# A change to a kernel

A Trainium2 kernel in raw Bass. Each change is traced through the code before it is run; then its result is given, and at the end why.

## The inputs

From the reference program:

~~~python
D_MODEL = 1024
BATCH = 1
SEQ = 256
DEPTH = 2
CHUNK = 64
Q_BLOCK = 128
ROPE_THETA = 10000.0
NORM_EPS = 1e-6
N_EVEN = (DEPTH + 1) // 2
N_ODD = DEPTH // 2
A_HEADS = D_MODEL // 128
A_HEAD_DIM = 64
A_LEFT_CHUNKS = 8
A_BAND = (A_LEFT_CHUNKS + 1) * CHUNK
A_MAX_REL = 256
A_WIDTH = A_HEADS * A_HEAD_DIM
B_HEADS = D_MODEL // 128
B_NOPE_DIM = 64
B_ROPE_DIM = 32
B_V_DIM = 64
B_Q_LORA = D_MODEL // 4
B_KV_LORA = D_MODEL // 8
B_WIDTH = B_HEADS * B_V_DIM
EVEN_IN = 3 * A_WIDTH + B_Q_LORA + B_KV_LORA + B_ROPE_DIM
EVEN_MIX = A_WIDTH + B_WIDTH
C_HEAD_DIM = 64
C_HEADS = D_MODEL // (2 * C_HEAD_DIM)
C_WIDTH = C_HEADS * 2 * C_HEAD_DIM
FF_DENSE = 2816
N_EXPERTS = 8
TOP_K = 2
FF_EXPERT = 3584
kernel_name = "hybrid_chunk_causal_relpos_mla_diffattn_moe"
_drawn_inputs = setup_inputs
def setup_inputs(seed: int = 0) -> dict:
    key = jax.random.key(seed)
    ks = iter(jax.random.split(key, 32))
    f32 = jnp.float32
    def w(shape, fan_in):
        return jax.random.normal(next(ks), shape, f32) * (fan_in ** -0.5)
    def gain(shape):
        return 1.0 + 0.02 * jax.random.normal(next(ks), shape, f32)
    x = jax.random.normal(next(ks), (BATCH, SEQ, D_MODEL), f32)
    offset = jax.random.randint(next(ks), (BATCH, 1), 0, 16, dtype=jnp.int32) * CHUNK
    positions = (offset + jnp.arange(SEQ, dtype=jnp.int32)[None, :]).astype(jnp.int32)
    return {
        "x": x,
        "positions": positions,
        "mix_norm_g": gain((DEPTH, D_MODEL)),
        "ffn_norm_g": gain((DEPTH, D_MODEL)),
        "w_in_even": w((N_EVEN, D_MODEL, EVEN_IN), D_MODEL),
        "rel_bias_a": 0.5 * jax.random.normal(next(ks), (N_EVEN, A_HEADS, 2 * A_MAX_REL + 1), f32),
        "q_norm_b": gain((N_EVEN, B_Q_LORA)),
        "w_uq_b": w((N_EVEN, B_Q_LORA, B_HEADS * (B_NOPE_DIM + B_ROPE_DIM)), B_Q_LORA),
        "kv_norm_b": gain((N_EVEN, B_KV_LORA)),
        "w_ukv_b": w((N_EVEN, B_KV_LORA, B_HEADS * (B_NOPE_DIM + B_V_DIM)), B_KV_LORA),
        "w_out_even": w((N_EVEN, EVEN_MIX, D_MODEL), EVEN_MIX),
        "w_in_odd": w((N_ODD, D_MODEL, 3 * C_WIDTH), D_MODEL),
        "lambda_q1": 0.1 * jax.random.normal(next(ks), (N_ODD, C_HEAD_DIM), f32),
        "lambda_k1": 0.1 * jax.random.normal(next(ks), (N_ODD, C_HEAD_DIM), f32),
        "lambda_q2": 0.1 * jax.random.normal(next(ks), (N_ODD, C_HEAD_DIM), f32),
        "lambda_k2": 0.1 * jax.random.normal(next(ks), (N_ODD, C_HEAD_DIM), f32),
        "subln_g": gain((N_ODD, 2 * C_HEAD_DIM)),
        "w_out_odd": w((N_ODD, C_WIDTH, D_MODEL), C_WIDTH),
        "w_gu_dense": w((N_EVEN, D_MODEL, 2 * FF_DENSE), D_MODEL),
        "w_down_dense": w((N_EVEN, FF_DENSE, D_MODEL), FF_DENSE),
        "w_router": w((N_ODD, D_MODEL, N_EXPERTS), D_MODEL),
        "w_gu_moe": w((N_ODD, N_EXPERTS, D_MODEL, 2 * FF_EXPERT), D_MODEL),
        "w_down_moe": w((N_ODD, N_EXPERTS, FF_EXPERT, D_MODEL), FF_EXPERT),
        "final_norm_g": gain((D_MODEL,)),
    }
def setup_inputs(seed=0):
    import zlib
    import numpy as np
    out = dict(_drawn_inputs(seed))
    spreads = {}
    factors = {'q_norm_b': 6.061, 'lambda_q2': 8.0, 'subln_g': 2.889, 'final_norm_g': 2.889}
    for name, (base, spread) in spreads.items():
        noise = np.random.default_rng([zlib.crc32(name.encode()), seed]).standard_normal(out[name].shape)
        drawn = base * np.exp(spread * noise) if base else spread * noise
        out[name] = __import__('jax').numpy.asarray(drawn.astype(out[name].dtype))
    for name, factor in factors.items():
        out[name] = (out[name] * factor).astype(out[name].dtype)
    return out
~~~

## The kernel

This version passes the check below. Parts that the changes do not touch are left out, as marked.

~~~python
import concourse.bass as bass
from concourse import mybir
from contextlib import ExitStack
import numpy as np
P = 128
D = 1024
S = 256
TT = S // P
KB = D // P
EVEN_IN = 1952
A_HEADS, A_DH, A_REL = 8, 64, 513
B_HEADS, B_NOPE, B_ROPE, B_V = 8, 64, 32, 64
B_QK = B_NOPE + B_ROPE
B_QL, B_KVL = 256, 128
C_HEADS, C_DH, C_DV = 8, 64, 128
FF_DENSE = 2816
# ... lines 17 to 20 left out
B_SCALE = B_QK ** -0.5
C_SCALE = C_DH ** -0.5
LAMBDA_INIT = 0.8 - 0.6 * float(np.exp(-0.3))
CH = 512
MAX_PASS = N_EXP + 3
C_ID, C_TRI, C_ONES, C_IOTA = 0, 128, 256, 384
# ... lines 27 to 29 left out
RAW, SPLIT = 6, 3
T_IN0, T_UQ, T_UKV, T_IN0V, T_OUT0 = 0, 6, 7, 8, 10
T_FFN = 14
N_FULL = FF_DENSE // CH
T_IN1 = T_FFN + 6 * N_FULL + 3
T_OUT1 = T_IN1 + 12
# ... lines 36 to 43 left out
def build(nc, a):
    F, R, I32 = mybir.dt.float32, mybir.dt.float32r, mybir.dt.int32
# ... lines 46 to 58 left out
    with ctx:
        def sb(name, shape, dt=F, where=ctx):
            return where.enter_context(nc.sbuf_tensor(name, shape, dt))
        def sem(name):
            return ctx.enter_context(nc.semaphore(name))
# ... lines 64 to 74 left out
        xn = sb("xn", [P, TT, D])
# ... lines 76 to 80 left out
        minus_half = sb("minus_half", [P, 32])
        ssq = sb("ssq", [P, 32])
        ms = sb("ms", [P, 32])
        rstd = sb("rstd", [P, 32])
# ... lines 85 to 88 left out
        rden = sb("rden", [P, 24, 4])
# ... lines 90 to 92 left out
        ident = consts[:, C_ID:C_ID + P]
# ... lines 94 to 100 left out
        g_sub = small_g[:, B_QL + B_KVL:]
        with ExitStack() as reuse:
            xhi = sb("xhi", [P, KB, S], R, reuse)
            xlo = sb("xlo", [P, KB, S], R, reuse)
# ... lines 105 to 108 left out
        with ExitStack() as reuse:
            proj = sb("proj", [P, TT, EVEN_IN], F, reuse)
# ... lines 111 to 116 left out
            with ExitStack() as again:
                lat = sb("lat", [P, TT, B_QL + B_KVL], F, again)
# ... lines 119 to 123 left out
            probs = [sb(f"probs{i}", [P, 384], F, reuse) for i in range(2)]
# ... lines 125 to 130 left out
        with ExitStack() as reuse:
# ... lines 132 to 139 left out
            diff = [sb(f"diff{i}", [P, 384], F, reuse) for i in range(2)]
            diffT = [sb(f"diffT{i}", [P, 384], F, reuse) for i in range(2)]
# ... lines 142 to 168 left out
        ps = ctx.enter_context(nc.psum_tensor("ps", [P, 8, CH], F))
        s_x = sem("x_loaded")
        s_consts, s_small, s_bias_in, s_lam_in, s_wr_in, s_pos = [sem(n) for n in (
            "consts_loaded", "small_gains_loaded", "bias_loaded", "lambda_loaded", "router_loaded", "positions_loaded")]
        s_gain = [sem(f"gain_loaded{i}") for i in range(2)]
        s_rows, s_gfull, s_gT, s_fr = [sem(n) for n in ("gain_rows_loaded", "gains_transposed", "gains_ready", "constants_rounded")]
        s_raw = [sem(f"raw_loaded{i}") for i in range(RAW)]
        s_hi, s_lo, s_used = sem("hi_ready"), sem("lo_ready"), sem("tile_used")
        full = [sem(f"bank_full{i}") for i in range(8)]
        free = [sem(f"bank_free{i}") for i in range(8)]
        s_sq, s_ms, s_rstd, s_xn = [sem(n) for n in ("squares_summed", "mean_ready", "rstd_ready", "normed")]
        s_hiT, s_loT = sem("left_hi_ready"), sem("left_lo_ready")
        s_dve, s_pool, s_const = sem("vector_step"), sem("pool_step"), sem("exponent_set")
        s_lat, s_rope, s_bias = [sem(n) for n in ("latents_normed", "rotated_b", "bias_masked")]
        s_trig, s_sin, s_lam = sem("angles_ready"), sem("sines_ready"), sem("lambda_terms")
        s_sc, s_nm, s_exp, s_diff = [sem(n) for n in ("scores_full", "maxima_ready", "exponentials_ready", "difference_ready")]
# ... lines 185 to 190 stand in the diff
        s_logT, s_logS = sem("logitsT_full"), sem("logitsT_ready")
        s_wr, s_log, s_dlt, s_ex, s_cho, s_rank, s_order = [sem(n) for n in (
            "router_split", "logits_full", "second_minus_first", "second_exp", "choice_ready", "ranks_full", "passes_ready")]
        s_tok, s_tlo = sem("tokens_hi"), sem("tokens_split")
        m_sel, m_aux, m_auxr, m_x, m_xhi, m_xlo, m_act, m_h, m_t, m_thi, m_tr, m_yhi, m_ylo, m_acc, m_add = [
            sem(n) for n in (
# ... lines 197 to 199 left out
        last_acc, last_add = sem("last_scatter_full"), sem("last_scatter_added")
        s_fin, s_out = sem("final_normed"), sem("stored")
        use, uses, fulls = {}, [0] * 8, [0] * 8
        def plan(key, bank, counted=True):
# ... lines 204 to 206 left out
        def plan_left(stage):
            for g in range(4):
                plan(("left", stage, g), 4 + g % 2, counted=False)
# ... lines 210 to 215 left out
        UNITS0, UNITS = A_HEADS + B_HEADS, A_HEADS + B_HEADS + C_HEADS
# ... lines 217 to 227 left out
        plan_heads("kA", 2)
        plan_columns("in0", 2, 1)
# ... lines 230 to 236 stand in the diff
        before_ffn = list(uses)
        plan_left(3)
        for c in range(6):
            plan_columns("in1", c, c % 2)
            if c == 2:
                plan_heads("qC", 4)
# ... lines 243 to 249 stand in the diff
        before_moe = list(uses)
        def wait_full(eng, key):
            eng.wait_ge(full[use[key][0]], use[key][1] + 1)
        def wait_free(eng, key):
            eng.wait_ge(free[use[key][0]], use[key][2] + 1)
        def bank(key):
            return ps[:, use[key][0], :]
        def spread(ap, shape, axis):
            return ap.unsqueeze(axis).to_broadcast(shape)
        def raw_count(n):
            return 16 * (n // RAW + 1)
        def width_of(n):
            return {0: 1664, 1: 1664, T_UQ: 1536, T_UKV: 1024}.get(n, 2048)
# ... lines 263 to 272 stand in the diff
        @block.sync
        def _(sp):
            for t in range(TT):
                sp.dma_start(h[:, t, :], a["x"][0, t * P:(t + 1) * P, :]).then_inc(s_x, 16)
            def load(n, dst_shape, src):
# ... lines 278 to 280 left out
                dst = raw[n % RAW][:, 0:k * m].rearrange("p (k m) -> p k m", k=k)
                sp.dma_start(dst, src).then_inc(s_raw[n % RAW], 16)
            for i, c in enumerate(IN0_ORDER[:3]):
                width = min(CH, EVEN_IN - c * CH)
# ... lines 285 to 296 left out
            with sp.Fori(1, N_FULL) as j:
                for r in range(6):
                    n = T_FFN + 4 + r
                    sp.wait_ge(s_lo, (j - 1) * 6 + (n - RAW + 1))
                    dst = raw[n % RAW][:, :].rearrange("p (k m) -> p k m", k=4)
                    if r < 4:
                        half, b = r // 2, r % 2
                        src = w_gu[:, 4 * b:4 * b + 4, ds(j * CH + half * FF_DENSE, CH)]
                    else:
                        src = w_dn[:, ds(j * 4 - 4, 4), (r - 4) * CH:(r - 3) * CH]
# ... lines 307 to 309 left out
            for half in range(2):
                at = half * FF_DENSE + N_FULL * CH
# ... lines 312 to 321 left out
            def expert_tiles(first, e):
                def put(i, src):
                    sp.wait_ge(s_lo, first + (i - RAW + 1))
                    n_slot = (T_MOE + i) % RAW
                    dst = raw[n_slot][:, :].rearrange("p (k m) -> p k m", k=4)
# ... lines 327 to 333 left out
                with sp.Fori(1, M_CH) as j:
                    for r in range(6):
                        sp.wait_ge(s_lo, (j - 1) * 6 + first + (4 + r - RAW + 1))
                        n_slot = (T_MOE + 4 + r) % RAW
                        dst = raw[n_slot][:, :].rearrange("p (k m) -> p k m", k=4)
                        src = gu(r // 2, r % 2, j * CH) if r < 4 else dn(j * 4 - 4, r - 4)
# ... lines 340 to 353 left out
        def _(act):
# ... lines 355 to 360 left out
            act.dma_start(small_g[:, B_QL:B_QL + B_KVL],
                          a["kv_norm_b"][0:1, :].to_broadcast([P, B_KVL])).then_inc(s_small, 16)
            act.dma_start(g_sub, a["subln_g"][0:1, :].to_broadcast([P, C_DV])).then_inc(s_small, 16)
# ... lines 364 to 366 left out
            def split(n):
# ... lines 368 to 371 left out
                nc.scalar.activation(whi[n % SPLIT][:, 0:w], raw[n % RAW][:, 0:w], ACT.Copy).then_inc(s_hi, 1)
            def upto(n):
                while done[0] <= n:
                    split(done[0])
                    done[0] += 1
            def squares(k):
# ... lines 378 to 385 stand in the diff
                            col = G_COL[GAIN[stage]] + 2 * g + i
                            last = nc.scalar.activation(xhi[:, 2 * g + i, :], bank(("left", stage, g))[:, i * S:(i + 1) * S],
                                                        ACT.Copy, scale=gT[:, col:col + 1])
                        last.then_inc(s_hiT, 1)
                        continue
                    nc.scalar.activation(xhi[:, 2 * g:2 * g + 2, :], bank(("left", stage, g)).rearrange(
                        "p (k s) -> p k s", k=2), ACT.Copy).then_inc(s_hiT, 1)
            def copy_out(key, dst, src=None, scale=1.0):
                nc.scalar.activation(dst, bank(key) if src is None else src, ACT.Copy,
                                     scale=scale).then_inc(free[use[key][0]], 1)
            def scale_of(k, t):
                return rstd[:, 2 * k + t:2 * k + t + 1]
            def heads_hi(name, dst, groups):
                for g in range(groups):
                    wait_full(act, (name, g))
                    nc.scalar.activation(dst[:, 2 * g:2 * g + 2, :].rearrange("p k s -> p (k s)"), bank((name, g)),
                                         ACT.Copy).then_inc(s_qkhi, 1)
            act.wait_ge(s_consts, 16)
# ... lines 404 to 428 stand in the diff
                copy_out(("in0", 0, t), proj[:, t, 0:CH], scale=scale_of(MIX0, t))
            wait_full(act, "lat0")
            nc.scalar.activation(lhi[:, 0:2, :], bank("lat0").rearrange("p (k s) -> p k s", k=2), ACT.Copy).then_inc(s_hiT, 1)
            wait_full(act, "lat1")
            nc.scalar.activation(lhi[:, 2, :], bank("lat1")[:, 0:S], ACT.Copy).then_inc(s_hiT, 1)
# ... lines 434 to 437 left out
            act.wait_ge(s_used, T_IN0 + 6)
# ... lines 439 to 448 left out
            for c in range(2):
                for t in range(TT):
                    src = bank(("ukv", c, t)).rearrange("p (a b) -> p a b", a=4)
# ... lines 452 to 464 left out
            def exponentials(u):
# ... lines 466 to 468 left out
                if u >= UNITS0 + 2:
                    act.wait_ge(s_diff, u - UNITS0 - 1)
                for m in range(1 if u < UNITS0 else 2):
                    for t, (c0, c1) in enumerate(((0, 128), (128, 384))):
                        col = 2 * m + t
                        src = biased[u % 2][:, c0:c1] if u < A_HEADS else ps[:, 2 * (u % 2) + m, c0:c1]
                        dst = probs[u % 2][:, c0:c1] if u < UNITS0 else probs1[u % 2][:, m, c0:c1]
                        last = nc.scalar.activation(
                            dst, src, ACT.Exp, bias=nmx[:, u, col:col + 1],
                            scale=1.0 if u < A_HEADS else B_SCALE if u < UNITS0 else C_SCALE,
                            accum_out=den[:, u, col:col + 1])
                last.then_inc(s_exp, 1)
            def probs_out(u, dst):
                act.wait_ge(s_ptf, u + 1)
# ... lines 483 to 494 stand in the diff
            upto(T_FFN + 3)
            def silu(j, width):
                for t in range(TT):
                    last = nc.scalar.activation(act_g[:, t, 0:width], ps[:, t, 0:width], ACT.Silu, scale=scale_of(FFN0, t))
                last.then_inc(f_act, 1)
            def hid_hi(j, k=4):
                act.wait_ge(f_t, j + 1)
                nc.scalar.activation(hidhi[:, 0:k, :], ps[:, 4:6, :].rearrange("p b (k s) -> p (b k) s", k=2)[:, 0:k, :],
                                     ACT.Copy).then_inc(f_hhi, 1)
            act.wait_ge(s_used, T_FFN + 2)
            act.wait_ge(s_rstd, RSTD[FFN0])
# ... lines 506 to 535 left out
            nc.scalar.activation(wrhi[:], wr[:], ACT.Copy).then_inc(s_wr, 1)
# ... lines 537 to 539 left out
            act.wait_ge(s_used, T_IN1 + 10)
            act.wait_ge(s_rstd, RSTD[MIX1])
# ... lines 542 to 544 left out
            upto(T_IN1 + 13)
            act.wait_ge(s_used, T_IN1 + 12)
            for t in range(TT):
# ... lines 548 to 568 stand in the diff
            left_hi(5)
            squares(FFN1)
            upto(T_MOE + 2)
            for t in range(TT):
                act.wait_ge(s_xn, t + 1)
                nc.scalar.activation(thi[:, t, :], xn[:, t, :], ACT.Copy).then_inc(s_tok, 1)
            act.wait_ge(s_dlt, 1)
            nc.scalar.activation(rs[:, 5, :], rs[:, 4, :], ACT.Exp).then_inc(s_ex, 1)
            def gathered_hi(p):
                act.wait_ge(m_x, p + 1)
                nc.scalar.activation(xghi[:], ps[:, 6:8, :].rearrange("p b (k s) -> p (b k) s", k=4),
                                     ACT.Copy).then_inc(m_xhi, 1)
            def output_hi(p):
                act.wait_ge(m_auxr, p + 1)
                act.wait_ge(s_used, p * M_TILES + (T_MOE + M_TILES))
                nc.scalar.activation(yhi[:], ps[:, 3:5, :].rearrange("p b n -> p (b n)"), ACT.Copy,
                                     scale=gslot[:, 0:1]).then_inc(m_yhi, 1)
# ... lines 586 to 627 left out
        def _(pool):
            steps = [0]
            def step(i):
                i.then_inc(s_pool, 1)
# ... lines 632 to 648 stand in the diff
                step(pool.tensor_copy(cc[:, :, cols], trig[:, 2, :, 16:48]))
                step(pool.tensor_scalar(ss[:, :, cols], trig[:, 3, :, 16:48], 2.0 * half - 1.0, None, ALU.mult))
            settle()
# ... lines 652 to 661 left out
            for t in range(TT):
                for half in range(2):
                    at = B_NOPE + 16 * half
                    pool.tensor_copy(kB[:, t, :, at:at + 16],
                                     spread(ropeB[:, 2 * half, t, :], [P, B_HEADS, 16], 1)).then_inc(s_rope, 1)
# ... lines 667 to 669 left out
            for t in range(TT):
# ... lines 671 to 675 left out
                pool.tensor_tensor(x1, ropeQ[:, 0, :, :], ropeQ[:, 1, :, :], ALU.subtract).then_inc(s_rope, 1)
                pool.tensor_tensor(x2, ropeQ[:, 2, :, :], ropeQ[:, 3, :, :], ALU.add).then_inc(s_rope, 1)
                pool.wait_ge(s_rope, 4 + 2 * (t + 1))
            rsqrt(3, 2 * FFN0, 2)
            rsqrt(4, 2 * MIX1, 2)
            pool.wait_ge(s_rstd, 4)
            for table in (cc, ss):
# ... lines 683 to 691 stand in the diff
            def step(i):
                i.then_inc(s_dve, 1)
                steps[0] += 1
            def settle():
                dve.wait_ge(s_dve, steps[0])
            def upto(n):
                while done[0] <= n:
                    m = done[0]
                    dve.wait_ge(s_hi, m + 1)
                    w = width_of(m)
                    dve.tensor_tensor(wlo[m % SPLIT][:, 0:w], raw[m % RAW][:, 0:w], whi[m % SPLIT][:, 0:w].bitcast(F),
# ... lines 703 to 709 stand in the diff
                mean(2 * k, 2, D).then_inc(s_ms, 1)
            def norm(k, gains, done_sem):
                dve.wait_ge(s_rstd, RSTD[k])
                dve.wait_ge(s_gain[gains], 16)
# ... lines 714 to 721 stand in the diff
                        for i in range(2):
                            col = G_COL[GAIN[stage]] + 2 * g + i
                            last = dve.scalar_tensor_tensor(xlo[:, 2 * g + i, :], bank(key)[:, i * S:(i + 1) * S], gT[:, col:col + 1],
                                                            xhi[:, 2 * g + i, :].bitcast(F), ALU.mult, ALU.subtract)
                        last.then_inc(s_loT, 1)
                        continue
                    dve.tensor_tensor(xlo[:, 2 * g:2 * g + 2, :], bank(key).rearrange("p (k s) -> p k s", k=2),
                                      xhi[:, 2 * g:2 * g + 2, :].bitcast(F), ALU.subtract).then_inc(s_loT, 1)
            def heads_lo(name, dst, groups, first):
                for g in range(groups):
                    dve.wait_ge(s_qkhi, first + g + 1)
                    dve.tensor_tensor(dst[1][:, 2 * g:2 * g + 2, :].rearrange("p k s -> p (k s)"), bank((name, g)),
                                      dst[0][:, 2 * g:2 * g + 2, :].rearrange("p k s -> p (k s)").bitcast(F),
                                      ALU.subtract).then_inc(free[use[(name, g)][0]], 1)
            def add_columns(stage, c):
                for t in range(TT):
                    part = h[:, t, c * CH:(c + 1) * CH]
# ... lines 739 to 745 stand in the diff
            dve.wait_ge(s_consts, 16)
            dve.wait_ge(s_pos, 16)
            step(dve.tensor_copy(pos_f[:], pos_i[:]))
            settle()
# ... lines 750 to 770 left out
            for t in range(TT):
                for i, (c0, c1) in enumerate(((0, B_QL), (B_QL, B_QL + B_KVL))):
                    col = LAT + 2 * t + i
# ... lines 774 to 783 left out
            for i in range(2):
                last = dve.tensor_tensor_reduce(out=lam_in[:, 2 * i, :], in0=lam_in[:, 2 * i, :], in1=lam_in[:, 2 * i + 1, :],
                                                scale=1.0, scalar=0.0, op0=ALU.mult, op1=ALU.add, accum_out=lam[:, i:i + 1])
# ... lines 787 to 798 left out
            def maxima(u):
                dve.wait_ge(s_sc, u + 1)
                if u < A_HEADS:
                    if u >= 2:
                        dve.wait_ge(s_exp, u - 1)
# ... lines 804 to 809 left out
                for m in range(maps):
                    for t, (c0, c1) in enumerate(((0, 128), (128, 384))):
                        col = 2 * m + t
                        src = biased[u % 2][:, c0:c1] if u < A_HEADS else ps[:, 2 * (u % 2) + m, c0:c1]
                        step(dve.reduce_max(mx[:, u, col:col + 1], src, AX.X))
# ... lines 815 to 835 stand in the diff
            upto(15)
            dve.wait_ge(s_used, T_OUT0 + 4)
            add_columns("out0", 1)
            left_lo(2)
# ... lines 840 to 935 left out
            def difference(u):
                dve.wait_ge(s_exp, u + 1)
# ... lines 938 to 945 left out
                for t, (c0, c1) in enumerate(((0, 128), (128, 384))):
                    last = dve.scalar_tensor_tensor(diff[u % 2][:, c0:c1], probs1[u % 2][:, 0, c0:c1], rden[:, u, t:t + 1],
                                                    scaled2[:, c0:c1], ALU.mult, ALU.subtract)
                last.then_inc(s_diff, 1)
                dve.wait_ge(s_diff, u - UNITS0 + 1)
# ... lines 951 to 975 stand in the diff
            dve.wait_ge(s_used, T_OUT1 + 4)
            add_columns("out1", 1)
            upto(T_MOE)
            left_lo(5)
# ... lines 980 to 982 left out
            for t in range(TT):
                dve.wait_ge(s_tok, t + 1)
                dve.tensor_tensor(tlo[:, t, :], xn[:, t, :], thi[:, t, :].bitcast(F), ALU.subtract).then_inc(s_tlo, 1)
# ... lines 986 to 990 left out
            dve.tensor_copy(logT[:], ps[0:N_EXP, 0, 0:S]).then_inc(s_logS, 1)
# ... lines 992 to 996 left out
            src = logit
# ... lines 998 to 1130 left out
        def _(pe):
            def three(out, left, right, start, stop):
                for i, (l, r) in enumerate(((0, 0), (0, 1), (1, 0))):
                    last = pe.matmul(out, left[l], right[r], start=start and i == 0, stop=stop and i == 2)
                return last
            def tile(n, k, m):
                return [w[n % SPLIT][:, 0:k * m].rearrange("p (k m) -> p k m", k=k) for w in (whi, wlo)]
# ... lines 1138 to 1143 stand in the diff
                        pe.wait_ge(free[b], n)
            def transposes(key, blocks):
                acquire(key)
# ... lines 1147 to 1150 left out
            def left_operand(stage, src, source=None, counts=()):
                for g in range(4):
                    if g % 2 == 0 and counts:
                        pe.wait_ge(source, counts[g // 2])
                    prior = LEFT[stage] - 4 + g - 2
                    if g >= 2:
                        pe.wait_ge(s_loT, prior + 1)
                    key = ("left", stage, g)
# ... lines 1159 to 1170 stand in the diff
                        for k in range(4):
                            kb = 4 * b + k
                            last = three(bank((stage, c, t))[:, 0:width],
                                         [x[:, kb, t * P:(t + 1) * P] for x in (xhi, xlo)],
                                         [x[:, k, :] for x in w], kb == 0, kb == KB - 1)
                    last.then_inc(s_used, 1)
            pe.wait_ge(s_consts, 16)
            pe.wait_ge(s_rows, 32)
            pe.transpose(ps[:, 0, 0:4 * KB], gain_rows[:, :], ident[0:4 * KB, 0:4 * KB]).then_inc(s_gfull, 1)
# ... lines 1180 to 1186 stand in the diff
            transposes("lat1", [lat[:, t, B_QL:B_QL + B_KVL] for t in range(TT)])
            columns("in0", 1, T_IN0 + 4)
            pe.wait_ge(s_loT, 6)
# ... lines 1190 to 1220 left out
            def scores(u):
                if u >= 2:
                    pe.wait_ge(s_exp, u - 1)
                for m in range(1 if u < UNITS0 else 2):
                    if u < A_HEADS:
                        rows = slice(64 * (u % 2), 64 * (u % 2) + 64)
# ... lines 1227 to 1229 left out
                    else:
                        rows = slice(64 * m, 64 * m + 64)
# ... lines 1232 to 1234 left out
                    for t in range(TT):
                        c0, c1 = ((0, 128), (128, 384))[t]
# ... lines 1237 to 1239 left out
                        else:
                            last = three(out, [x[:, t * P:(t + 1) * P] for x in q], [x[:, 0:c1 - c0] for x in k],
                                         t == 0 or not masked, not masked)
                    if masked:
# ... lines 1244 to 1250 stand in the diff
                for i in range(3):
                    last = pe.transpose(ps[:, 4 + u % 2, i * P:(i + 1) * P], src[:, i * P:(i + 1) * P], ident)
# ... lines 1253 to 1266 stand in the diff
            scores(1)
# ... lines 1268 to 1278 stand in the diff
                for t in range(TT):
                    for k in range(kb):
                        last = three(ps[:, b + t, 0:width], [x[:, first + k, t * P:(t + 1) * P] for x in (xhi, xlo)],
                                     [x[:, k, :] for x in w], first + k == 0, first + k == KB - 1)
                last.then_inc(s_used, 1)
            def hid_transposes(j, k=4):
                pe.wait_ge(f_h, j + 1)
                for i in range(k):
                    for t in range(TT):
                        at = (2 * (i % 2) + t) * P
                        last = pe.transpose(ps[:, 4 + i // 2, at:at + P], hid[:, t, i * P:(i + 1) * P], ident)
                last.then_inc(f_t, 1)
            for r in range(4):
                if r < 2:
                    pe.wait_ge(s_loT, LEFT[2] - 2 + 2 * r)
# ... lines 1294 to 1337 left out
            for i in range(4):
                half, t = i // 2, i % 2
                pe.wait_ge(f_add, 4 * LAST + i - 1)
                for k in range(2):
                    last = three(ps[:, 6 + t, :], [x[:, k, t * P:(t + 1) * P] for x in (hidhi, hidlo)],
                                 [x[:, k, half * CH:(half + 1) * CH] for x in w], k == 0, k == 1)
# ... lines 1344 to 1350 stand in the diff
                    for g in range(4):
                        transposes((name, g), [rotated[:, t, k * P:(k + 1) * P]
                                               for k in (2 * g, 2 * g + 1) for t in range(TT)])
            all_read(before_units1)
            scores(UNITS0)
            scores(UNITS0 + 1)
# ... lines 1357 to 1367 stand in the diff
            for k in range(KB):
                last = three(ps[0:N_EXP, 0, 0:S], [wrhi[:, k, :], wrlo[:, k, :]], [x[:, k, :] for x in (xhi, xlo)],
# ... lines 1370 to 1397 left out
            def expert_pass(p, first):
                def ready(i, turns=0):
# ... lines 1400 to 1478 left out
    at = C_FREQ
# ... lines 1480 to 1500 left out
~~~

## The check

Each version is built for the chip and then run in the instruction-level simulator with its race detector on. The run must end, and the outputs must be finite and agree with the reference within bounds. A version can fail by a data race, a semaphore race, a deadlock, NaN or inf, wrong values, a read of memory that it has not written, or a refusal by the build. The simulator fills memory that was never written with NaN and refuses most reads of bytes that still belong to an earlier tile.

## Change 1, to the kernel above

~~~diff
--- before.py
+++ after.py
@@ -185,6 +185,8 @@
         s_ptf, s_pT, s_of, s_mix = [sem(n) for n in ("probsT_full", "probsT_ready", "head_full", "head_out")]
         s_qkhi, s_tab = sem("heads_hi_ready"), sem("tables_scaled")
         s_rot, s_sqc, s_sub = sem("rotated_c"), sem("head_squares"), sem("heads_normed")
+        s_prn = sem("probs_over_sum")
+        c_t, c_hi, c_lo = sem("headT_full"), sem("headT_hi"), sem("headT_lo")
         s_res = sem("residual_added")
         f_act, f_h, f_t, f_hhi, f_ht, f_d, f_add = [sem(n) for n in (
             "ffn_silu", "ffn_hidden", "ffn_hidT_full", "ffn_hidT_hi", "ffn_hidT_ready", "ffn_down_full", "ffn_down_added")]
@@ -230,7 +232,6 @@
         plan_heads("qB", 4)
         plan_heads("kB", 4)
         before_units0 = list(uses)
-        plan_left(1)
         plan_columns("out0", 0, 0)
         plan_columns("out0", 1, 1)
         plan_left(2)
@@ -243,7 +244,6 @@
             if c == 4:
                 plan_heads("kC", 4)
         before_units1 = list(uses)
-        plan_left(4)
         plan_columns("out1", 0, 0)
         plan_columns("out1", 1, 1)
         plan_left(5)
@@ -263,10 +263,10 @@
         MIX0, FFN0, MIX1, FFN1, FINAL = range(5)
         LAT, SUBLN = 10, 16
         SQ = {MIX0: 2, FFN0: 8, MIX1: 10, FFN1: 12, FINAL: 14}
-        LEFT = {0: 4, 1: 10, 2: 14, 3: 18, 4: 22, 5: 26}
+        LEFT = {0: 4, 1: 10, 2: 14, 3: 18, 5: 22}
         GAIN = {0: MIX0, 2: FFN0, 3: MIX1, 5: FFN1}
         G_COL = {MIX0: 0, MIX1: KB, FFN0: 2 * KB, FFN1: 3 * KB}
-        RSTD = {MIX0: 1, FFN0: 3, MIX1: 4, FFN1: 6, FINAL: 7}
+        RSTD = {MIX0: 1, FFN0: 3, MIX1: 4, FFN1: 5 + C_HEADS, FINAL: 6 + C_HEADS}
         LAST = N_FULL
         T_LAST = T_FFN + 6 * N_FULL - 2
         block = ctx.enter_context(nc.Block())
@@ -378,8 +378,8 @@
                 for t in range(TT):
                     nc.scalar.activation(xn[:, t, :], h[:, t, :], ACT.Square,
                                          accum_out=ssq[:, 2 * k + t:2 * k + t + 1]).then_inc(s_sq, 1)
-            def left_hi(stage):
-                for g in range(4):
+            def left_hi(stage, groups=range(4)):
+                for g in groups:
                     wait_full(act, ("left", stage, g))
                     if stage in GAIN:
                         for i in range(2):
@@ -404,25 +404,29 @@
             nc.scalar.activation(ident_r[:], ident, ACT.Copy)
             nc.scalar.activation(mask_r[:], mask, ACT.Copy).then_inc(s_fr, 1)
             act.wait_ge(s_gT, 1)
-            left_hi(0)
+            left_hi(0, (0, 1))
+            upto(0)
+            left_hi(0, (2, 3))
+            upto(1)
             squares(MIX0)
+            upto(3)
+            act.wait_ge(s_used, T_IN0 + 2)
+            act.wait_ge(s_rstd, RSTD[MIX0])
+            for t in range(TT):
+                copy_out(("in0", 3, t), proj[:, t, 1536:EVEN_IN], bank(("in0", 3, t))[:, 0:416], scale_of(MIX0, t))
+            for t in range(TT):
+                wait_free(act, ("in0", 3, t))
+            for t in range(TT):
+                for c0, c1 in ((0, B_QL), (B_QL, B_QL + B_KVL)):
+                    col = LAT + 2 * t + (c0 > 0)
+                    nc.scalar.activation(lat[:, t, c0:c1], proj[:, t, 1536 + c0:1536 + c1], ACT.Square,
+                                         accum_out=ssq[:, col:col + 1]).then_inc(s_sq, 1)
+            upto(4)
             for hd in range(A_HEADS):
                 row = a["rel_bias_a"][0, hd:hd + 1, P + 1:P + 1 + S]
                 act.dma_start(bias[:, hd, :], bass.AP(row.tensor, row.offset, [[1, P], [1, S]])).then_inc(s_bias_in, 16)
             for i, name in enumerate(("lambda_q1", "lambda_k1", "lambda_q2", "lambda_k2")):
                 act.dma_start(lam_in[:, i, :], a[name][0:1, :].to_broadcast([P, C_DH])).then_inc(s_lam_in, 16)
-            upto(3)
-            act.wait_ge(s_used, T_IN0 + 2)
-            act.wait_ge(s_rstd, RSTD[MIX0])
-            for t in range(TT):
-                copy_out(("in0", 3, t), proj[:, t, 1536:EVEN_IN], bank(("in0", 3, t))[:, 0:416], scale_of(MIX0, t))
-            for t in range(TT):
-                wait_free(act, ("in0", 3, t))
-            for t in range(TT):
-                for c0, c1 in ((0, B_QL), (B_QL, B_QL + B_KVL)):
-                    col = LAT + 2 * t + (c0 > 0)
-                    nc.scalar.activation(lat[:, t, c0:c1], proj[:, t, 1536 + c0:1536 + c1], ACT.Square,
-                                         accum_out=ssq[:, col:col + 1]).then_inc(s_sq, 1)
             upto(5)
             act.wait_ge(s_used, T_IN0 + 4)
             for t in range(TT):
@@ -483,12 +487,19 @@
                 if u >= 2:
                     act.wait_ge(s_of, u - 1)
                 nc.scalar.activation(dst[u % 2][:, :], ps[:, 4 + u % 2, 0:384], ACT.Copy).then_inc(s_pT, 1)
+            def left1_hi(groups):
+                for g in groups:
+                    act.wait_ge(s_mix, 4 * g + 4)
+                    nc.scalar.activation(xhi[:, 2 * g:2 * g + 2, :].rearrange("p k s -> p (k s)"),
+                                         xn[:, g // 2, g % 2 * CH:(g % 2 + 1) * CH], ACT.Copy).then_inc(s_hiT, 1)
             exponentials(0)
             for u in range(UNITS0):
                 if u + 1 < UNITS0:
                     exponentials(u + 1)
                 probs_out(u, probsT)
-            left_hi(1)
+                if u == UNITS0 - 2:
+                    left1_hi((0, 1, 2))
+            left1_hi((3,))
             upto(15)
             left_hi(2)
             squares(FFN0)
@@ -548,21 +559,28 @@
                 copy_out(("in1", 5, t), vC[:, t, CH:2 * CH], scale=scale_of(MIX1, t))
             upto(T_OUT1 + 2)
             exponentials(UNITS0)
-            for u in range(UNITS0, UNITS):
+            for i in range(C_HEADS + 1):
+                u = UNITS0 + i
                 if u + 1 < UNITS:
                     exponentials(u + 1)
-                probs_out(u, diffT)
-                for v in ([u - 1] if u > UNITS0 else []) + ([u] if u == UNITS - 1 else []):
-                    act.wait_ge(s_mix, v + 1)
-                    if v > UNITS0:
-                        act.wait_ge(s_sqc, v - UNITS0)
+                if u < UNITS:
+                    probs_out(u, diffT)
+                if i:
+                    hd = i - 1
+                    act.wait_ge(s_mix, u)
+                    if hd:
+                        act.wait_ge(s_sqc, hd)
                     for t in range(TT):
-                        hd = v - UNITS0
                         col = SUBLN + C_HEADS * t + hd
                         last = nc.scalar.activation(junk[:, t, :], xn[:, t, hd * C_DV:(hd + 1) * C_DV], ACT.Square,
                                                     accum_out=ssq[:, col:col + 1])
                     last.then_inc(s_sqc, 1)
-            left_hi(4)
+                if i >= 4:
+                    nc.scalar.activation(xhi[:, i - 4, :], ps[:, 6 + (u - 1) % 2, S:2 * S], ACT.Copy).then_inc(c_hi, 1)
+            for i, n in enumerate((2, 1)):
+                act.wait_ge(c_t, i + 1)
+                nc.scalar.activation(xhi[:, C_HEADS - 3 + 2 * i:C_HEADS - 3 + 2 * i + n, :].rearrange("p k s -> p (k s)"),
+                                     ps[:, 4 + i, 0:n * S], ACT.Copy).then_inc(c_hi, 1)
             act.dma_start(gain[0][:], a["ffn_norm_g"][1:2, :].to_broadcast([P, D])).then_inc(s_gain[0], 16)
             act.dma_start(gain[1][:], a["final_norm_g"].rearrange("(a n) -> a n", a=1).to_broadcast([P, D])).then_inc(s_gain[1], 16)
             upto(T_MOE)
@@ -632,17 +650,18 @@
                 steps[0] += 1
             def settle():
                 pool.wait_ge(s_pool, steps[0])
-            def rsqrt(count, c0, n):
+            def rsqrt(count, c0, n, stride=1):
+                cols = slice(c0, c0 + (n - 1) * stride + 1, stride)
                 pool.wait_ge(s_ms, count)
-                pool.tensor_tensor(rstd[:, c0:c0 + n], ms[:, c0:c0 + n], minus_half[:, 0:n], ALU.pow).then_inc(s_rstd, 1)
+                pool.tensor_tensor(rstd[:, cols], ms[:, cols], minus_half[:, 0:n], ALU.pow).then_inc(s_rstd, 1)
             pool.memset(minus_half[:], -0.5).then_inc(s_const, 1)
             pool.wait_ge(s_const, 1)
             rsqrt(1, 0, 2)
+            rsqrt(2, LAT, 4)
             pool.wait_ge(s_bias_in, 16 * A_HEADS)
             pool.wait_ge(s_consts, 16)
             pool.tensor_tensor(bias[0:64, :, 0:64], bias[0:64, :, 0:64],
                                spread(mask[0:64, :], [64, A_HEADS, 64], 1), ALU.add).then_inc(s_bias, 1)
-            rsqrt(2, LAT, 4)
             pool.wait_ge(s_sin, 2)
             for half in range(2):
                 cols = slice(32 * half, 32 * half + 32)
@@ -683,9 +702,10 @@
                 for t in range(TT):
                     pool.tensor_scalar(table[:, t, :], table[:, t, :], rstd[:, 2 * MIX1 + t:2 * MIX1 + t + 1], None,
                                        ALU.mult).then_inc(s_tab, 1)
-            rsqrt(5, SUBLN, 16)
-            rsqrt(6, 2 * FFN1, 2)
-            rsqrt(7, 2 * FINAL, 2)
+            for hd in range(C_HEADS):
+                rsqrt(5 + hd, SUBLN + hd, TT, C_HEADS)
+            rsqrt(5 + C_HEADS, 2 * FFN1, 2)
+            rsqrt(6 + C_HEADS, 2 * FINAL, 2)
         @block.vector
         def _(dve):
             done, steps = [0], [0]
@@ -703,7 +723,8 @@
                                       ALU.subtract).then_inc(s_lo, 1)
                     done[0] += 1
             def mean(c0, n, width, stride=1):
-                return dve.tensor_scalar(ms[:, c0:c0 + n * stride:stride], ssq[:, c0:c0 + n * stride:stride],
+                cols = slice(c0, c0 + (n - 1) * stride + 1, stride)
+                return dve.tensor_scalar(ms[:, cols], ssq[:, cols],
                                          1.0 / width, EPS, ALU.mult, ALU.add)
             def rstd_of(k):
                 dve.wait_ge(s_sq, SQ[k])
@@ -714,8 +735,8 @@
                 for t in range(TT):
                     dve.scalar_tensor_tensor(xn[:, t, :], h[:, t, :], rstd[:, 2 * k + t:2 * k + t + 1], gain[gains][:, :],
                                              ALU.mult, ALU.mult).then_inc(done_sem, 1)
-            def left_lo(stage):
-                for g in range(4):
+            def left_lo(stage, groups=range(4)):
+                for g in groups:
                     dve.wait_ge(s_hiT, LEFT[stage] - 3 + g)
                     key = ("left", stage, g)
                     if stage in GAIN:
@@ -739,7 +760,9 @@
                     dve.tensor_tensor(part, part, bank((stage, c, t)), ALU.add).then_inc(s_res, 1)
             dve.wait_ge(s_gfull, 1)
             dve.tensor_copy(gT[:], ps[:, 0, 0:4 * KB]).then_inc(s_gT, 1)
-            left_lo(0)
+            left_lo(0, (0, 1))
+            upto(0)
+            left_lo(0, (2, 3))
             upto(1)
             rstd_of(MIX0)
             upto(2)
@@ -815,21 +838,34 @@
                 settle()
                 scale = 1.0 if u < A_HEADS else B_SCALE if u < UNITS0 else C_SCALE
                 dve.tensor_scalar(nmx[:, u, 0:2 * maps], mx[:, u, 0:2 * maps], -scale, None, ALU.mult).then_inc(s_nm, 1)
-            def head_out(u):
+            def over_sum(u):
+                dve.wait_ge(s_exp, u + 1)
                 step(dve.reciprocal(rden[:, u, 0:2], den[:, u, 0:2]))
                 settle()
-                dve.wait_ge(s_of, u + 1)
-                for t in range(TT):
-                    last = dve.tensor_scalar(xn[:, t, 64 * u:64 * u + 64], ps[:, 6 + u % 2, 64 * t:64 * t + 64],
-                                             rden[:, u, t:t + 1], None, ALU.mult)
-                last.then_inc(s_mix, 1)
+                for t, (c0, c1) in enumerate(((0, 128), (128, 384))):
+                    last = dve.tensor_scalar(probs[u % 2][:, c0:c1], probs[u % 2][:, c0:c1], rden[:, u, t:t + 1], None, ALU.mult)
+                last.then_inc(s_prn, 1)
+            def left1_lo(groups):
+                for g in groups:
+                    dve.wait_ge(s_hiT, LEFT[1] - 3 + g)
+                    dve.tensor_tensor(xlo[:, 2 * g:2 * g + 2, :].rearrange("p k s -> p (k s)"),
+                                      xn[:, g // 2, g % 2 * CH:(g % 2 + 1) * CH],
+                                      xhi[:, 2 * g:2 * g + 2, :].rearrange("p k s -> p (k s)").bitcast(F),
+                                      ALU.subtract).then_inc(s_loT, 1)
             maxima(0)
             maxima(1)
+            over_sum(0)
             for u in range(UNITS0):
+                if u + 1 < UNITS0:
+                    over_sum(u + 1)
                 if u + 2 < UNITS0:
                     maxima(u + 2)
-                head_out(u)
-            left_lo(1)
+                if u == UNITS0 - 1:
+                    left1_lo((0, 1, 2))
+                dve.wait_ge(s_of, u + 1)
+                rows, at = slice(64 * (u % 2), 64 * (u % 2) + 64), u // 2 % 4 * S
+                dve.tensor_copy(xn[rows, u // 8, at:at + S], ps[rows, 6 + u % 2, 0:S]).then_inc(s_mix, 1)
+            left1_lo((3,))
             upto(13)
             dve.wait_ge(s_used, T_OUT0 + 2)
             add_columns("out0", 0)
@@ -951,25 +987,36 @@
             maxima(UNITS0)
             maxima(UNITS0 + 1)
             difference(UNITS0)
-            for u in range(UNITS0, UNITS):
+            for i in range(C_HEADS + 2):
+                u = UNITS0 + i
                 if u + 1 < UNITS:
                     difference(u + 1)
                 if u + 2 < UNITS:
                     maxima(u + 2)
-                dve.wait_ge(s_of, u + 1)
-                hd = u - UNITS0
-                dve.tensor_copy(xn[:, :, hd * C_DV:(hd + 1) * C_DV],
-                                ps[:, 6 + u % 2, 0:2 * C_DV].rearrange("p (t d) -> p t d", t=TT)).then_inc(s_mix, 1)
-            dve.wait_ge(s_sqc, C_HEADS)
-            mean(SUBLN, 16, C_DV).then_inc(s_ms, 1)
-            dve.wait_ge(s_rstd, 5)
-            for t in range(TT):
-                heads = xn[:, t, :].rearrange("p (a b) -> p a b", a=C_HEADS)
-                scale = spread(rstd[:, SUBLN + 8 * t:SUBLN + 8 * t + 8], [P, C_HEADS, C_DV], 2)
-                step(dve.tensor_tensor(heads, heads, scale, ALU.mult))
-                settle()
-                dve.tensor_tensor(heads, heads, spread(g_sub, [P, C_HEADS, C_DV], 1), ALU.mult).then_inc(s_sub, 1)
-            left_lo(4)
+                if 0 <= i - 2 < C_HEADS:
+                    hd = i - 2
+                    dve.wait_ge(s_rstd, RSTD[MIX1] + 1 + hd)
+                    for t in range(TT):
+                        head = xn[:, t, hd * C_DV:(hd + 1) * C_DV]
+                        col = SUBLN + C_HEADS * t + hd
+                        last = dve.scalar_tensor_tensor(head, head, rstd[:, col:col + 1], g_sub, ALU.mult, ALU.mult)
+                    last.then_inc(s_sub, 1)
+                if u < UNITS:
+                    dve.wait_ge(s_of, u + 1)
+                    dve.tensor_copy(xn[:, :, i * C_DV:(i + 1) * C_DV],
+                                    ps[:, 6 + u % 2, 0:2 * C_DV].rearrange("p (t d) -> p t d", t=TT)).then_inc(s_mix, 1)
+                if 0 <= i - 1 < C_HEADS:
+                    dve.wait_ge(s_sqc, i)
+                    mean(SUBLN + i - 1, TT, C_DV, C_HEADS).then_inc(s_ms, 1)
+                if 0 <= i - 4 < C_HEADS - 3:
+                    dve.wait_ge(c_hi, i - 3)
+                    dve.tensor_tensor(xlo[:, i - 4, :], ps[:, 6 + (u - 1) % 2, S:2 * S], xhi[:, i - 4, :].bitcast(F),
+                                      ALU.subtract).then_inc(c_lo, 1)
+            for i, n in enumerate((2, 1)):
+                dve.wait_ge(c_hi, C_HEADS - 2 + i)
+                blocks = slice(C_HEADS - 3 + 2 * i, C_HEADS - 3 + 2 * i + n)
+                dve.tensor_tensor(xlo[:, blocks, :].rearrange("p k s -> p (k s)"), ps[:, 4 + i, 0:n * S],
+                                  xhi[:, blocks, :].rearrange("p k s -> p (k s)").bitcast(F), ALU.subtract).then_inc(c_lo, 1)
             upto(T_OUT1 + 3)
             dve.wait_ge(s_used, T_OUT1 + 2)
             add_columns("out1", 0)
@@ -1138,6 +1185,8 @@
             def acquire(key):
                 if use[key][2]:
                     pe.wait_ge(free[use[key][0]], use[key][2])
+            def halves(stage):
+                return s_loT, LEFT[stage] - 2, LEFT[stage]
             def all_read(counts):
                 for b, n in enumerate(counts):
                     if n:
@@ -1159,12 +1208,14 @@
                     for i, (k, t) in enumerate(((2 * g, 0), (2 * g, 1), (2 * g + 1, 0), (2 * g + 1, 1))):
                         last = pe.transpose(ps[:, use[key][0], i * P:(i + 1) * P], src[:, t, k * P:(k + 1) * P], ident)
                     last.then_inc(full[use[key][0]], 1)
-            def columns(stage, c, n, width=CH, left=None):
+            def columns(stage, c, n, width=CH, left=None, between=None):
                 for t in range(TT):
                     acquire((stage, c, t))
                 for b in range(2):
-                    if left is not None:
-                        pe.wait_ge(s_loT, LEFT[left] - 2 + 2 * b)
+                    if b and between:
+                        between()
+                    if left:
+                        pe.wait_ge(left[0], left[1 + b])
                     pe.wait_ge(s_lo, n + b + 1)
                     w = tile(n + b, 4, width)
                     for t in range(TT):
@@ -1180,7 +1231,7 @@
             pe.wait_ge(s_x, 16 * TT)
             left_operand(0, h)
             pe.wait_ge(s_gT, 1)
-            columns("in0", 3, T_IN0, 416, left=0)
+            columns("in0", 3, T_IN0, 416, left=halves(0))
             columns("in0", 0, T_IN0 + 2)
             pe.wait_ge(s_lat, 4)
             transposes("lat0", [lat[:, t, k * P:(k + 1) * P] for k in range(2) for t in range(TT)])
@@ -1244,7 +1295,12 @@
                         last = pe.matmul(ps[:, b, 0:CH].rearrange("p (t c) -> p t c", t=TT)[:, :, 64:128], ident_r[:],
                                          spread(mask_r[:], [P, TT, 64], 1), start=False, stop=True)
                 last.then_inc(s_sc, 1)
-            def unit(u, src, value, width, ready, count, last_unit):
+            def headT(hd, b, at):
+                pe.wait_ge(s_sub, hd + 1)
+                for t in range(TT):
+                    last = pe.transpose(ps[:, b, at + t * P:at + (t + 1) * P], xn[:, t, hd * C_DV:(hd + 1) * C_DV], ident)
+                return last
+            def unit(u, src, value, ready, count, last_unit):
                 pe.wait_ge(ready, count)
                 if u >= 2:
                     pe.wait_ge(s_pT, u - 1)
@@ -1253,14 +1309,25 @@
                 last.then_inc(s_ptf, 1)
                 if u + 2 < last_unit:
                     scores(u + 2)
-                pe.wait_ge(s_pT, u + 1)
+                if u < UNITS0 + 3:
+                    pe.wait_ge(s_pT, u + 1)
                 if u >= 2:
                     pe.wait_ge(s_mix, u - 1)
+                if u >= UNITS0 + 3:
+                    if u >= UNITS0 + 5:
+                        pe.wait_ge(c_lo, u - UNITS0 - 4)
+                    headT(u - UNITS0 - 3, 6 + u % 2, S)
+                    pe.wait_ge(s_pT, u + 1)
                 out = ps[:, 6 + u % 2, :]
                 dst = probsT if u < UNITS0 else diffT
-                pe.matmul(out[:, 0:width], dst[u % 2][:, 0:P], value(0), start=True, stop=True)
-                pe.matmul(out[:, width:2 * width], dst[u % 2][:, P:2 * P], value(0), start=True, stop=False)
-                pe.matmul(out[:, width:2 * width], dst[u % 2][:, 2 * P:3 * P], value(1), start=False, stop=True)\
+                if u < UNITS0:
+                    out = out[64 * (u % 2):64 * (u % 2) + 64, :]
+                    pe.matmul(out[:, 0:S], value(0), dst[u % 2][:, 0:S], start=True, stop=False)
+                    pe.matmul(out[:, P:S], value(1), dst[u % 2][:, S:S + P], start=False, stop=True).then_inc(s_of, 1)
+                    return
+                pe.matmul(out[:, 0:C_DV], dst[u % 2][:, 0:P], value(0), start=True, stop=True)
+                pe.matmul(out[:, C_DV:2 * C_DV], dst[u % 2][:, P:2 * P], value(0), start=True, stop=False)
+                pe.matmul(out[:, C_DV:2 * C_DV], dst[u % 2][:, 2 * P:3 * P], value(1), start=False, stop=True)\
                     .then_inc(s_of, 1)
             all_read(before_units0)
             scores(0)
@@ -1268,11 +1335,9 @@
             for u in range(UNITS0):
                 def value(t):
                     return proj[:, t, 1024 + 64 * u:1088 + 64 * u] if u < A_HEADS else vB[:, t, u - A_HEADS, :]
-                unit(u, probs[u % 2], value, 64, s_exp, u + 1, UNITS0)
-            pe.wait_ge(s_mix, UNITS0)
-            left_operand(1, xn)
+                unit(u, probs[u % 2], value, s_prn, u + 1, UNITS0)
             for c in range(2):
-                columns("out0", c, T_OUT0 + 2 * c, left=None if c else 1)
+                columns("out0", c, T_OUT0 + 2 * c, left=None if c else halves(1))
             left_operand(2, h, s_res, (2, 4))
             def dense(n, b, first, width=CH, kb=4):
                 w = tile(n, kb, width)
@@ -1344,7 +1409,7 @@
                 last.then_inc(f_d if i < 3 else s_used, 1)
             left_operand(3, h, f_add, (4 * LAST + 2, 4 * LAST + 4))
             for c in range(6):
-                columns("in1", c, T_IN1 + 2 * c, left=None if c else 3)
+                columns("in1", c, T_IN1 + 2 * c, left=None if c else halves(3))
                 if c in (2, 4):
                     name, c0 = ("qC", 0) if c == 2 else ("kC", 2)
                     pe.wait_ge(s_rot, 2 * c0 + 4)
@@ -1357,11 +1422,17 @@
             for u in range(UNITS0, UNITS):
                 def value(t):
                     return vC[:, t, C_DV * (u - UNITS0):C_DV * (u - UNITS0 + 1)]
-                unit(u, diff[u % 2], value, C_DV, s_diff, u - UNITS0 + 1, UNITS)
-            pe.wait_ge(s_sub, TT)
-            left_operand(4, xn)
+                unit(u, diff[u % 2], value, s_diff, u - UNITS0 + 1, UNITS)
+            def last_heads():
+                pe.wait_ge(s_pT, UNITS)
+                headT(C_HEADS - 3, 4, 0)
+                headT(C_HEADS - 2, 4, S).then_inc(c_t, 1)
+                headT(C_HEADS - 1, 5, 0).then_inc(c_t, 1)
             for c in range(2):
-                columns("out1", c, T_OUT1 + 2 * c, left=None if c else 4)
+                if c == 0:
+                    columns("out1", c, T_OUT1, left=(c_lo, C_HEADS // 2, C_HEADS - 1), between=last_heads)
+                else:
+                    columns("out1", c, T_OUT1 + 2)
             left_operand(5, h, s_res, (6, 8))
             pe.wait_ge(s_loT, LEFT[5])
             pe.wait_ge(s_wr, 2)
~~~

### Trace

1. Hunks in order.
- New semaphores s_prn, c_t, c_hi, c_lo.
- plan_left(1) and plan_left(4) go. LEFT loses 4 and LEFT[5] becomes 22. RSTD for FFN1/FINAL becomes 13/14.
- ACT: left_hi takes groups; stage 0 is interleaved with tile splits; the latent squares move ahead of the bias DMAs; left1_hi copies xn into xhi; the odd unit loop gains c_hi copies from banks 6/7, then 4/5.
- Pool: rsqrt gets a stride, rsqrt(2) moves up, and SUBLN becomes eight steps.
- DVE: mean gets an exact slice; over_sum scales probs; left1_lo; transposed head copies into xn; the odd loop is pipelined over ten trips.
- PE: halves, `between`, headT, swapped operands in even units, last_heads.

2. Counts.
- s_hiT/s_loT run 4 (stage 0), 6 (latents), 10, 14, 18, 22, as LEFT says. left1_hi group 0 makes 7, and left1_lo waits `LEFT[1] - 3 + g` = 7.
- For stage 5 the PE waits 19 at g=2 and left_lo waits 19..22.
- s_ms/s_rstd: MIX0 1, latents 2, FFN0 3, MIX1 4, heads 5..12, FFN1 13, FINAL 14. `RSTD[MIX1] + 1 + hd` is 5..12.
- The removed plan_left entries were counted=False and lose their left_operand increments too.

3. Does the stage 0 interleaving lock? DVE `upto(0)` waits s_hi 1. ACT gives it after groups 0 and 1, needing only raw tile 0. PE group 2 waits s_loT 1, which precedes that. Columns wait s_loT 2 and s_lo 1, then 4 and 2. ACT `upto(4)` needs s_used 2, already waited for. Pool's rsqrt(2) needs s_ms 2 from the latent squares, which no longer sit behind the bias DMAs. DVE's own waits around that mean are left out, but s_bias is produced later on Pool and its visible purpose is the scores. Nothing printed closes a cycle.

4. Slices. Head 7: `slice(23, 32, 8)` gives columns 23 and 31 of 32. The old form would have ended at 39; the new one stays inside.

5. over_sum. It waits s_exp u+1, inverts den, settles, scales probs[u%2] in place and increments s_prn; the PE waits s_prn u+1 before transposing. Can ACT overwrite probs[u%2] with unit u+2 too early? exponentials(u+2) is issued after probs_out(u), which has `act.wait_ge(s_ptf, u + 1)`, and s_ptf follows the scaled read. Ordered.

6. Even loop liveness. DVE u=0: over_sum(1) needs s_exp 2, from ACT's exponentials(1), needing maxima(1), already issued. maxima(2) needs scores(2) in unit(0), after transposes needing s_prn 1. Middle u=7: over_sum(8) needs exponentials(8), which needs maxima(8), issued at u=6. Last: at u=15 left1_lo needs s_hiT 9. ACT gives it after probs_out(14) and s_mix 12, and unit 11 was copied long before. No cycle.

7. Even arithmetic. probsT columns 0:256 are keys 0-127 by all 256 queries; columns 256:384 are keys 128-255 by queries 128-255. So `value(0)` against 0:S gives [64,256], and `value(1)` adds into P:S. The first matmul starts and the second accumulates where bits are set. The Trainium skill's PSUM page says last_mm has no observable effect on hardware and that the hardware allows a synchronised mid-group read. For odd u the output starts at partition 64 with 64 columns, a legal column tile by the tensor engine page. The DVE copy keeps the same partitions on both sides.

8. Layout. Unit u goes to block u//2, rows 64*(u%2), xn[·, u//8, (u//2%4)*256]. Group g reads xn[:, g//2, g%2*512:+512], blocks 2g and 2g+1. Units 4g..4g+3 fill these, matching `s_mix, 4*g+4`. Group 3 waits s_mix 16. The old feature 64u+d lands at partition 64(u%2)+d of block u//2, as the weights expect.

9. xhi is now written during units 14 and 15 and during the odd units. PE reads from in0 and in1 precede every s_of, hence every s_mix. Does xhi share bytes with a buffer still live, since it sits in an ExitStack? in0 already reads xhi while proj is written, so those two must be apart; the remaining allocation lines (105-108, 111-116, 119-123, 125-130, 132-139, 142-168) are left out. This stays open.

10. Odd loop, banks 6/7. At unit u≥19 headT(u-19) writes bank 6+u%2 columns 256:512, after s_mix u-1 (the DVE copy of u-2 is done) and, from u=21, c_lo u-20. At u=21 that is c_lo 1, covering head 0 from unit 19. ACT trip i reads bank 6+(u-1)%2 after s_mix u, so unit u-1's matmuls and DVE copy are over; the PE returns to that bank at u+1 only after c_lo i-3. DVE reads it after c_hi. Trip 8: ACT reads head 4 from bank 7 after s_mix 24. No two engines share a bank.

11. Do the start=True matmuls after headT destroy columns 256:512? The PSUM page states that first_mm clears bits and leaves data, so the later reads see the transpose.

12. Odd liveness. PE unit u needs s_sub u-18, the norm in DVE trip u-17, that is unit u-1's trip, before that trip's own s_of wait. That norm needs the mean from the trip before, which needs s_sqc from the ACT trip of the same number; ACT there needs s_ptf and s_diff from differences already issued. c_lo u-20 also falls in unit u-1's trip. Trip 9 norms head 7. No cycle. xn in place: the Square reads end before s_sqc, before the norm. mean for head i-1 follows the norm of head i-2, so ms is never rewritten under Pool.

13. Tail. Out1 tile b=0 waits c_lo 4 (heads 0..3), then last_heads waits s_pT 24, freeing banks 4/5, and s_sub 6..8. ACT reads bank 4 at c_t 1 and bank 5 at c_t 2; c_hi 6, 7 and c_lo 6, 7 match the wait of 7. Scores banks 0-3 are idle, since unit 23 waited s_pT 24, after its exponentials. Tile b=0 also needs s_lo T_OUT1+1 before DVE's final loop, while the printed `upto(T_OUT1 + 3)` comes after it. ACT splits to T_OUT1+2 before the units; the matching DVE call would lie in lines 840-935, left out. If it were absent, PE, ACT and DVE would lock.

14. g_sub, xn and rstd all start at partition 0 in SBUF, so scalar_tensor_tensor is legal. squares(FFN0) overwrites xn only after left_hi(2), behind s_res and left1_lo. left_operand(5) reuses banks 4/5 after s_res 6, behind the c_lo reads.

15. Weighing. No fault is found in the printed lines. The two residual risks are unseen: an early DVE split of tile T_OUT1, and aliasing of xhi. The riskiest new access is headT's half-bank in 6/7, closed by `pe.wait_ge(c_lo, u - UNITS0 - 4)`. The forecast is a pass.

Verdict before the run: it passes the check (chance of passing: 83 in 100).

### Result

The version passed the check.

## Why change 1 passed

A near version failed with a data race:

~~~text
PsumBankConflict: PSUM bank conflict (core 0): PE WRITE(ps) and the earlier DVE READ(ps) both use PSUM bank 6, partitions 0-31, and nothing orders them: the earlier instruction is DVE instruction #394 and engine PE is only synchronized with DVE instructions through #393.
Prior Instruction I-1993 : DVE TensorCopy wait:S[head_full]>=19 out=[dt.float32@xn_set+256:[[2048, 128], [1024, 2], [1, 128]]] in=[dt.float32@ps_set+3072:[[4096, 128], [1, 256]]]  update:S[head_out]++1
[cut]
~~~

From that version to this one (the hunks that bear on the fault; 4 others are left out):

~~~diff
--- before.py
+++ after.py
@@ -576,7 +576,10 @@
                                                     accum_out=ssq[:, col:col + 1])
                     last.then_inc(s_sqc, 1)
-                if 0 <= i - 3:
-                    act.wait_ge(c_t, i - 2)
-                    nc.scalar.activation(xhi[:, i - 3, :], ps[:, 6 + (i - 3) % 2, S:2 * S], ACT.Copy).then_inc(c_hi, 1)
+                if i >= 4:
+                    nc.scalar.activation(xhi[:, i - 4, :], ps[:, 6 + (u - 1) % 2, S:2 * S], ACT.Copy).then_inc(c_hi, 1)
+            for i, n in enumerate((2, 1)):
+                act.wait_ge(c_t, i + 1)
+                nc.scalar.activation(xhi[:, C_HEADS - 3 + 2 * i:C_HEADS - 3 + 2 * i + n, :].rearrange("p k s -> p (k s)"),
+                                     ps[:, 4 + i, 0:n * S], ACT.Copy).then_inc(c_hi, 1)
             act.dma_start(gain[0][:], a["ffn_norm_g"][1:2, :].to_broadcast([P, D])).then_inc(s_gain[0], 16)
             act.dma_start(gain[1][:], a["final_norm_g"].rearrange("(a n) -> a n", a=1).to_broadcast([P, D])).then_inc(s_gain[1], 16)
@@ -1006,8 +1009,13 @@
                     dve.wait_ge(s_sqc, i)
                     mean(SUBLN + i - 1, TT, C_DV, C_HEADS).then_inc(s_ms, 1)
-                if 0 <= i - 3:
-                    dve.wait_ge(c_hi, i - 2)
-                    dve.tensor_tensor(xlo[:, i - 3, :], ps[:, 6 + (i - 3) % 2, S:2 * S], xhi[:, i - 3, :].bitcast(F),
+                if 0 <= i - 4 < C_HEADS - 3:
+                    dve.wait_ge(c_hi, i - 3)
+                    dve.tensor_tensor(xlo[:, i - 4, :], ps[:, 6 + (u - 1) % 2, S:2 * S], xhi[:, i - 4, :].bitcast(F),
                                       ALU.subtract).then_inc(c_lo, 1)
+            for i, n in enumerate((2, 1)):
+                dve.wait_ge(c_hi, C_HEADS - 2 + i)
+                blocks = slice(C_HEADS - 3 + 2 * i, C_HEADS - 3 + 2 * i + n)
+                dve.tensor_tensor(xlo[:, blocks, :].rearrange("p k s -> p (k s)"), ps[:, 4 + i, 0:n * S],
+                                  xhi[:, blocks, :].rearrange("p k s -> p (k s)").bitcast(F), ALU.subtract).then_inc(c_lo, 1)
             upto(T_OUT1 + 3)
             dve.wait_ge(s_used, T_OUT1 + 2)
@@ -1288,11 +1296,9 @@
                                          spread(mask_r[:], [P, TT, 64], 1), start=False, stop=True)
                 last.then_inc(s_sc, 1)
-            def headT(hd):
+            def headT(hd, b, at):
                 pe.wait_ge(s_sub, hd + 1)
-                if hd >= 2:
-                    pe.wait_ge(c_lo, hd - 1)
-                for t in range(TT):
-                    last = pe.transpose(ps[:, 6 + hd % 2, S + t * P:S + (t + 1) * P], xn[:, t, hd * C_DV:(hd + 1) * C_DV], ident)
-                last.then_inc(c_t, 1)
+                for t in range(TT):
+                    last = pe.transpose(ps[:, b, at + t * P:at + (t + 1) * P], xn[:, t, hd * C_DV:(hd + 1) * C_DV], ident)
+                return last
             def unit(u, src, value, ready, count, last_unit):
                 pe.wait_ge(ready, count)
@@ -1304,9 +1310,13 @@
                 if u + 2 < last_unit:
                     scores(u + 2)
-                if u >= UNITS0 + 3:
-                    headT(u - UNITS0 - 3)
-                pe.wait_ge(s_pT, u + 1)
+                if u < UNITS0 + 3:
+                    pe.wait_ge(s_pT, u + 1)
                 if u >= 2:
                     pe.wait_ge(s_mix, u - 1)
+                if u >= UNITS0 + 3:
+                    if u >= UNITS0 + 5:
+                        pe.wait_ge(c_lo, u - UNITS0 - 4)
+                    headT(u - UNITS0 - 3, 6 + u % 2, S)
+                    pe.wait_ge(s_pT, u + 1)
                 out = ps[:, 6 + u % 2, :]
                 dst = probsT if u < UNITS0 else diffT
~~~

The tightest place is `headT(u - UNITS0 - 3, 6 + u % 2, S)`, a PE write into half of a bank whose other half DVE copies out. The near version wrote `ps[:, 6 + hd % 2, ...]` and called it before `pe.wait_ge(s_mix, u - 1)`. At unit 19 that is head 0 into bank 6, where unit 18's output lies.

The latest DVE step that PE had waited for by then was the one behind `pe.wait_ge(s_sub, hd + 1)`. In the DVE trip for unit 18, the norm that gives s_sub 1 stands before the copy out of bank 6. The message agrees: DVE #394 waits `head_full>=19`, writes at xn offset 256 (unit 18's slot), and PE is synchronized only through #393. Different columns do not help: the message and the PSUM page both count by bank and partitions.

This version takes unit u's own bank, 7 at unit 19, after `s_mix` u-1 = 18, so unit 17's copy from bank 7 is over and unit 18's copy is in the other bank. From unit 21 `pe.wait_ge(c_lo, u - UNITS0 - 4)` also holds PE until ACT and DVE have read the previous transposed head there. ACT reads head `i - 4` only after `act.wait_ge(s_mix, u)`, when unit u-1's copy is done. The last three heads go to banks 4 and 5 after `pe.wait_ge(s_pT, UNITS)`.

On a chip. No chip run of this version is shown, and a pass in the simulator leaves that open.

The trace in hindsight. The forecast was right. Step 10 decided it: it matched `6 + u % 2` with `s_mix` u-1, which is the order that the near version lacked, and with c_lo 1 at unit 21, a wait that the near version already had. Step 15 is wrong to call the access closed by the c_lo wait: that wait starts only at unit 21, and the near version held the same count (`pe.wait_ge(c_lo, hd - 1)`) and still raced at unit 19. The bank choice and the `s_mix` wait close it there, and step 10 had both. Step 13's doubt, an earlier DVE split of tile T_OUT1, rested on left-out lines, as did step 9's on sharing of xhi and step 3's on DVE's waits around the latent mean; the pass settles all three for the simulator.

To carry over. When a new PE write is put into the spare half of a PSUM bank, find every other engine's access to that whole bank and check that the wait before the write counts past it. A semaphore raised by the same engine just ahead of its read does not cover that read.
